# A change to a kernel

A Trainium2 kernel in Tile. Each change is traced through the code before it is run; then its result is given, and at the end why.

## The inputs

From the reference program:

~~~python
D_MODEL = 1024
BATCH = 1
SEQ = 256
DEPTH = 1
LRU_WIDTH = 512
LRU_BLOCKS = 8
LRU_BLOCK_DIM = LRU_WIDTH // LRU_BLOCKS
LRU_C = 8.0
CONV_WIDTH = 4
GDN_HEADS = 4
GDN_DK = 128
GDN_DV = 128
GDN_CHUNK = 64
SB_HEADS = 8
SB_DH = 64
SB_BLOCK = 128
GLA_HEADS = 4
GLA_DK = 128
GLA_DV = 128
GLA_GATE_RANK = 16
GLA_TAU = 16.0
GLA_CHUNK = 16
N_BRANCHES = 4
BRANCH_WIDTH = 512
N_EXPERTS = 16
N_GROUPS = 4
EXPERTS_PER_GROUP = N_EXPERTS // N_GROUPS
TOP_K = 2
D_EXPERT = 512
LN_EPS = 1e-5
NORM_EPS = 1e-6
DN_ALPHA = (2 * DEPTH) ** 0.25
DN_BETA = (8 * DEPTH) ** -0.25
IN_SPLITS = (
    LRU_WIDTH,
    3 * GDN_HEADS * GDN_DK,
    GDN_HEADS,
    GDN_HEADS,
    GDN_HEADS * GDN_DV,
    3 * SB_HEADS * SB_DH,
    GLA_HEADS * (2 * GLA_DK + GLA_DV),
    GLA_GATE_RANK,
    GLA_HEADS * GLA_DV,
    N_BRANCHES * D_MODEL,
)
D_IN = sum(IN_SPLITS)
_first_inputs = first_inputs
_narrow_inputs = first_inputs
DEPTH_2 = 2
N_MIXERS = 2
N_LAYERS_A = (DEPTH_2 + 1) // 2
def setup_inputs(seed=0):
    out = dict(first_inputs(seed))
    for name, value in second_inputs(seed + 1).items():
        if name != "x":
            out[name + "_2"] = value
    return out
def setup_inputs(seed=0):
    import zlib
    import numpy as np
    out = dict(_drawn_inputs(seed))
    spreads = {}
    factors = {'ada_b_2': 6.74,
     'pre_norm_2': 7.525,
     'post_norm_2': 8.0,
     'diff_lambda_2': 8.0,
     'diff_subln_2': 8.0}
    for name, (base, spread) in spreads.items():
        noise = np.random.default_rng([zlib.crc32(name.encode()), seed]).standard_normal(out[name].shape)
        drawn = base * np.exp(spread * noise) if base else spread * noise
        out[name] = __import__('jax').numpy.asarray(drawn.astype(out[name].dtype))
    for name, factor in factors.items():
        out[name] = (out[name] * factor).astype(out[name].dtype)
    return out
~~~

## The kernel

This version passes the check below. Parts that the changes do not touch are left out, as marked.

~~~python
import math
from contextlib import ExitStack, contextmanager
import numpy as np
import concourse.bass as bass
import concourse.bacc as bacc
import concourse.tile as tile
from concourse import mybir
from concourse.bass_utils import run_bass_kernel_spmd
from concourse.masks import make_identity
F32 = mybir.dt.float32
F32R = mybir.dt.float32r
BF16 = mybir.dt.bfloat16
I32 = mybir.dt.int32
AF = mybir.ActivationFunctionType
OP = mybir.AluOpType
PSUM = bass.MemoryType.PSUM
DRAM = bass.MemoryType.DRAM
P = 128
T = 256
D = 1024
KC = D // P
# ... lines 22 to 25 left out
def behind(tc, chain):
    with ExitStack() as c:
        for i in chain:
            c.enter_context(tc.issue_after(i))
        yield
SHIFT = {"whi": (0, 0x20, 0x08), "wlo": (0x38, 0x10, 0x30)}
class Weights:
    def __init__(self, tc, pool, n_raw=3, n_split=3, ahead=1):
        self.tc, self.nc, self.pool = tc, tc.nc, pool
        self.after = []
        self.splitting = True
        self.bufs = {"raw": n_raw, "whi": n_split, "wlo": n_split, "wex": 0, "rex": 0, "b4": 0, "wey": 0, "wez": 0, "wea": 0, "x": 0}
# ... lines 38 to 41 left out
        self.raw = {}
        self.split = {}
        self.next_dma = self.next_split = self.pos = self.low = 0
# ... lines 45 to 47 left out
        self.held = None
# ... lines 49 to 53 left out
        self.bufs[tag] = n
# ... lines 55 to 66 left out
    def _free(self, tag):
# ... lines 68 to 73 left out
        return j < (self.pos - 1 if self.slabs[j][0] == "ada" else self.low)
# ... lines 75 to 87 left out
    def _dma(self, j):
        kind, parts, a, b = self.slabs[j][:4]
        tag = self._raw_tag(j)
        if tag == "b4":
# ... lines 92 to 94 left out
            self.raw[j] = two = [self.pools[tag].tile([P, h, b], F32, name=tag, tag=tag, bufs=8) for _ in range(2)]
# ... lines 96 to 101 left out
        self.raw[j] = t
        tv = t[:, :a * b].rearrange("p (a b) -> p a b", a=a)
        with behind(self.tc, self.tenth if tag == "wez" else []):
            for sl, src in parts:
                p0, rows = sl[4] if len(sl) > 4 else 0, src.shape[0]
                ins = self.nc.sync.dma_start(out=tv[p0:p0 + rows, sl[0]:sl[1], sl[2]:sl[3]], in_=src).ins
        if j == 10:
            self.tenth = [ins]
# ... lines 110 to 112 left out
    def _split_ops(self, i):
# ... lines 114 to 120 left out
        for c0 in range(0, n, SPL):
            c1 = min(n, c0 + SPL)
            nc.scalar.activation(hi[:, c0:c1], t[:, c0:c1], AF.Copy)
            nc.vector.tensor_tensor(lo[:, c0:c1], t[:, c0:c1], hi[:, c0:c1].bitcast(F32), op=OP.subtract)
# ... lines 125 to 143 left out
    def next(self):
        while self.slabs[self.pos][0] == "ada":
            self.side(self.slabs[self.pos][4], self._take())
        return self._take()
    def side_some(self, n):
        while n and self.pos < len(self.slabs) and self.slabs[self.pos][0] == "ada":
            self.side(self.slabs[self.pos][4], self._take())
            n -= 1
    def group(self, n):
        self.held = self.pos
        r = [self.next() for _ in range(n)]
        self.held = None
        return r
    def retire(self, tag):
        assert self.hist[tag][-1][0] < self.pos
        self.bufs[tag] = 0
        return lambda shape, dt, name: self.pools[tag].tile(shape, dt, name=name, tag=tag, bufs=1)
    def hold(self):
        self.held = self.pos
    def release(self, last=False):
# ... lines 164 to 166 left out
        self.held = i + 1
        self.low = max(self.low, self.held)
# ... lines 169 to 171 left out
    def _take(self):
        i = self.pos
        self.pos += 1
        kind, parts, a, b = self.slabs[i][:4]
        self.n_used += kind == "split"
        self.low = max(self.low, i if self.held is None else self.held)
# ... lines 178 to 285 left out
def scaled(k, t, x, ss, xn):
    nc = k.nc
    r = rms(k, ss)
    k.chain = [nc.scalar.activation(xn[:, :512], x[:, t, :512], AF.Copy, scale=r).ins,
               nc.vector.tensor_scalar(xn[:, 512:], x[:, t, 512:], r, None, op0=OP.mult).ins]
    return xn
def xpose(k, t, xn, a, b, xT):
# ... lines 293 to 306 left out
    return [s.ins, v.ins]
def xsplit(k, t, xT):
    ts = slice(t * P, (t + 1) * P)
    for h in range(2):
        hs = slice(4 * h, 4 * h + 4)
        k.nc.scalar.activation(xT.h[:, hs, ts], xT.f[:, hs, ts], AF.Copy)
        k.nc.vector.tensor_tensor(xT.l[:, hs, ts], xT.f[:, hs, ts], xT.h[:, hs, ts].bitcast(F32), op=OP.subtract)
def xpose_plain(k, t, xn, xTh, xTl):
    nc = k.nc
    ts = slice(t * P, (t + 1) * P)
    for h in range(2):
# ... lines 318 to 322 left out
        c = [nc.scalar.activation(xTh[:, hs, ts], ps, AF.Copy).ins,
             nc.vector.tensor_tensor(xTl[:, hs, ts], ps, xTh[:, hs, ts].bitcast(F32), op=OP.subtract).ins]
    return c
def ln_params(nc, a, nm, t):
    for i, s in enumerate("gb"):
        src = a[f"{nm}_{s}"][0]
# ... lines 329 to 344 left out
def mixer_consts(k, cp, tp):
# ... lines 346 to 367 left out
    low = tp.tile([P, P], F32, name="low", tag="mc_low", bufs=1)
    nc.gpsimd.memset(low, 1.0)
    nc.gpsimd.affine_select(out=low, in_=low, pattern=[[-1, P]], compare_op=OP.is_gt, fill=0.0,
                            base=0, channel_multiplier=1)
    for l in range(6):
        nc.vector.scalar_tensor_tensor(k.lev[:, l], xf, float(2 << l), low, op0=OP.is_ge, op1=OP.mult)
    nc.vector.tensor_tensor(k.lev[:, 0:5], k.lev[:, 0:5], k.lev[:, 1:6], op=OP.subtract)
    k.lev0n = tp.tile([P, P], F32, name="lev0n")
    nc.gpsimd.memset(low, -1.0)
    nc.gpsimd.affine_select(out=low, in_=low, pattern=[[1, P]], compare_op=OP.is_gt, fill=0.0,
                            base=0, channel_multiplier=-1)
    nc.vector.scalar_tensor_tensor(k.lev0n, xf, 1.0, low, op0=OP.is_equal, op1=OP.mult)
# ... lines 380 to 389 left out
def mixer_slabs(w_in, w_branch, w_out):
# ... lines 391 to 397 left out
    (_, src), = parts
# ... lines 399 to 418 left out
class Mixer:
    def __init__(self, k, ctx, a, x, xTh, xTl):
# ... lines 421 to 425 left out
        self.pp = e(tc.tile_pool(name="mpers", bufs=1))
        self.tp = e(tc.tile_pool(name="mtmp", bufs=2))
# ... lines 428 to 451 left out
    def pst(self, tag, shape, bufs=2):
# ... lines 453 to 478 left out
    def conv(self, out, ps, w, nch, bias=None):
        nc = self.k.nc
        for c in range(nch):
            if bias is None:
                nc.scalar.activation(out[:, c], ps[:, c], AF.Copy, scale=w(3, c))
# ... lines 484 to 489 left out
        k, nc, pp, tp = self.k, self.k.nc, self.pp, self.tp
# ... lines 491 to 566 left out
    def gdn_in(self, later, then):
# ... lines 568 to 592 left out
        for _ in self.bg:
            pass
    def gdn_pre(self):
        k, nc, pp, tp = self.k, self.k.nc, self.pp, self.tp
# ... lines 597 to 603 left out
        nc.vector.tensor_tensor(ed, pg[:, 8:12], gcc[:, 0], op=OP.subtract)
# ... lines 605 to 609 left out
        for c in range(2):
# ... lines 611 to 613 left out
            for h in range(4):
                nc.vector.scalar_tensor_tensor(dt[:, c, h], gb[:, h], gcc[:, c, h:h + 1], k.neg, op0=OP.subtract, op1=OP.add)
# ... lines 616 to 621 left out
        for c in range(2):
            cs = slice(c * P, (c + 1) * P)
            bb = self.pst("gdn", [P, 4, P])
            for h in range(4):
                nc.tensor.transpose(bb[:, h], self.beta[:, c, h:h + 1].to_broadcast([P, P]), k.ident)
            da = self.b2([P, 4, P], "da")
            nc.vector.tensor_tensor(da, dt[:, c], bb, op=OP.mult)
# ... lines 629 to 640 left out
            nc.scalar.activation(TN[c], pt, AF.Copy)
        self.gs = dt, qd, ed, nbe, AT, TT, TN
    def gdn(self):
        k, nc, pp, tp = self.k, self.k.nc, self.pp, self.tp
        dt, qd, ed, nbe, AT, TT, TN = self.gs
        for l in range(1, 7):
            for c in range(2):
# ... lines 648 to 656 left out
                nc.vector.tensor_tensor(TT[c], TT[c], p3, op=OP.subtract)
                yield
                if l < 6:
# ... lines 660 to 662 left out
                    nc.scalar.activation(TN[c], p2, AF.Copy)
# ... lines 664 to 667 left out
        at = {}
# ... lines 669 to 706 left out
        nc.scalar.activation(oT[:, :, 0:P], po, AF.Copy)
# ... lines 708 to 711 left out
        R = self.b2([P, 4, P], "R")
# ... lines 713 to 724 left out
        nc.scalar.activation(oT[:, :, P:T], po, AF.Copy)
        self.g_o = oT
    def out_norm(self, oT, wcol, gate, yh, yl):
        k, nc, tp = self.k, self.k.nc, self.tp
        for h in range(0, 4, 2):
# ... lines 730 to 743 left out
            nc.scalar.activation(yh[:, hs], y, AF.Copy)
            nc.vector.tensor_tensor(yl[:, hs], y, yh[:, hs].bitcast(F32), op=OP.subtract)
# ... lines 746 to 751 left out
    def gla_in(self):
        nc, pp, tp = self.k.nc, self.pp, self.tp
# ... lines 754 to 756 left out
        for t, sc in ((self.lk, 1.0), (self.lq, 128 ** -0.5)):
            for s in range(2):
                ps = self.fm2()
                nc.scalar.activation(t[:, 2 * s:2 * s + 2], ps, AF.Copy, scale=sc)
# ... lines 761 to 763 left out
    def gla_gates(self):
        k, nc, pp, tp = self.k, self.k.nc, self.pp, self.tp
        bc = self.c4("l_bc")
        for hh in range(2):
# ... lines 768 to 778 left out
            nc.vector.scalar_tensor_tensor(u, u, 0.0, e, op0=OP.min, op1=OP.subtract)
# ... lines 780 to 789 left out
        nc.vector.tensor_tensor(el, lst, mid, op=OP.subtract)
# ... lines 791 to 795 left out
        nc.vector.tensor_tensor(d3, b3, mid.to_broadcast([P, 32, 32]), op=OP.subtract)
# ... lines 797 to 807 left out
    def gla(self):
        k, nc, pp, tp = self.k, self.k.nc, self.pp, self.tp
        at = self.k.b4.tile([P, 2, 4, P], F32, name="l_at", tag="b4", bufs=N4)
# ... lines 811 to 817 left out
        for c in range(2):
# ... lines 819 to 827 left out
            nc.scalar.activation(kd[:, c], pk, AF.Copy)
# ... lines 829 to 832 left out
        for c in range(2):
# ... lines 834 to 855 left out
            nc.scalar.activation(oT[:, :, c * P:(c + 1) * P], po, AF.Copy)
        self.l_o = oT
    def sb_qk(self, i):
# ... lines 859 to 862 left out
        self.k.nc.scalar.activation(t[:, 2 * s:2 * s + 2], self.fm2(), AF.Copy, scale=sc)
# ... lines 864 to 868 left out
    def sb_exp(self):
# ... lines 870 to 872 left out
        for q in range(4):
# ... lines 874 to 884 left out
            self.last = nc.scalar.activation(e, e, AF.Exp, scale=-1.0).ins
            self.zs.append(zs)
            self.sp.append(e)
    def sb(self, yh, yl):
        k, nc = self.k, self.k.nc
        with behind(k.tc, [self.last]):
            self.lru_ln()
            for e in self.sp:
                last = nc.scalar.activation(e, e, AF.Ln, bias=1.0).ins
        for q, (zs, e) in enumerate(zip(self.zs, self.sp)):
            nc.vector.scalar_tensor_tensor(e, zs, 0.0, e, op0=OP.max, op1=OP.add)
            for s in range(2):
# ... lines 897 to 899 left out
                nc.vector.tensor_tensor(zs[:, s], zs[:, s], cps, op=OP.subtract)
# ... lines 901 to 909 left out
            nc.scalar.activation(yh[:, q], po, AF.Copy)
            nc.vector.tensor_tensor(yl[:, q], po, yh[:, q].bitcast(F32), op=OP.subtract)
    def lru_in(self):
        tp = self.tp
# ... lines 914 to 919 left out
    def lru(self, yh, yl):
        k, nc, tp, xc = self.k, self.k.nc, self.tp, self.xc
# ... lines 922 to 948 left out
        nc.scalar.activation(yh, xc, AF.Copy)
        nc.vector.tensor_tensor(yl, xc, yh.bitcast(F32), op=OP.subtract)
    def merge(self, n, y, then=None):
        k, nc, tp = self.k, self.k.nc, self.tp
# ... lines 953 to 978 left out
    def run(self, later, then):
        k, nc, tp = self.k, self.k.nc, self.tp
# ... lines 981 to 1001 left out
        for _ in self.bg:
# ... lines 1003 to 1010 left out
        for c in range(0, KC, 2):
            cs = slice(c, c + 2)
            src = accs[c // 4][:, c % 4:c % 4 + 2]
            nc.scalar.activation(mh[:, cs], src, AF.Copy)
            nc.vector.tensor_tensor(ml[:, cs], src, mh[:, cs].bitcast(F32), op=OP.subtract)
def mixer_out(k, mh, ml, yps):
    nc = k.nc
    def chunk(t, i, wv):
        ts = slice(t * P, (t + 1) * P)
        wh, wl = wv
        for c, j in cj(2, i == 3):
            kc = 2 * i + c
            js = slice(j * 512, (j + 1) * 512)
            mm3(nc, yps(t, j), mh[:, kc, ts], ml[:, kc, ts], wh[:, c, js], wl[:, c, js], kc == 0, kc == KC - 1)
# ... lines 1025 to 1027 left out
def layer_norm(k, v, w, scr, ax, y, yscale, g, b, out, mid=None, scaled=None):
# ... lines 1029 to 1048 left out
    return mu, last.ins
E = 16
# ... lines 1051 to 1056 left out
def moe_slabs(wg, wu, wd):
    out = []
    raw = lambda w, r: ("raw",) + rows_slab(w, r, r + 1 * RB * P)[1:]
    for q in range(0, E, 2):
# ... lines 1061 to 1066 left out
def router_consts(k, a):
    nc, cp = k.nc, k.consts
    wr = cp.tile([P, KC, 2 * E], F32, name="wr")
# ... lines 1070 to 1073 left out
def router_bias(k, bcol, psum_tile):
    nc = k.nc
    pb = psum_tile([P, E])
    for kc in range(KC):
        nc.tensor.matmul(pb, bcol[:, kc:kc + 1].to_broadcast([P, P]), k.router[0][:, kc, 0:E], start=kc == 0, stop=kc == KC - 1)
    k.lnw = k.consts.tile([P, E], F32, name="lnw")
    nc.vector.tensor_copy(k.lnw, pb)
class Router:
    def __init__(self, k, pool, x):
# ... lines 1083 to 1085 left out
        self.fold = tile([P, E], "fold")
        k.nc.gpsimd.memset(self.fold, 0.0)
        for i in range(0, P, 32):
            k.nc.gpsimd.tensor_copy(self.fold[i:i + E], k.ident[i:i + E, i:i + E])
        self.lg = tile([P, 2, P], "rt_lg")
        self.sc, self.bi, self.sel, self.pos = (tile([P, 2, E], "rt_" + n) for n in ("sc", "bi", "sel", "pos"))
# ... lines 1092 to 1097 left out
    def logits(self, t, w):
        k, nc = self.k, self.k.nc
        xT = self.lp.tile([P, KC, P], F32, name="wT", tag="wT", bufs=1)
        for h in range(2):
# ... lines 1102 to 1105 left out
            if h:
                self.evac = nc.scalar.activation(xT[:, 4 * h:4 * h + 4], pt, AF.Copy).ins
# ... lines 1108 to 1114 left out
        self.pf = k.bank([P, E], "pf")
        self.folded = nc.tensor.matmul(self.pf, self.lg[:, t], self.fold, start=True, stop=True).ins
    def score(self, t, r):
        nc, sc = self.k.nc, self.sc[:, t]
        nc.vector.scalar_tensor_tensor(sc, self.pf, r, self.k.lnw, op0=OP.mult, op1=OP.add)
        self.last_act = nc.scalar.activation(sc, sc, AF.Sigmoid).ins
    def pick(self, t):
# ... lines 1122 to 1129 left out
        V.max(out=gm, in_=gs)
        V.memset(gm[:, 1:8], HUGE)
        V.match_replace(out=gs, in_to_replace=gm, in_values=gs, imm_value=2 * HUGE)
        V.tensor_scalar(gs, gs, HUGE, -BIG, op0=OP.is_le, op1=OP.mult)
        V.tensor_tensor(b4, b4, gs[:, 0:4].unsqueeze(2).to_broadcast([P, 4, 4]), op=OP.add)
        V.max(out=em, in_=bi)
        V.memset(em[:, 2:8], HUGE)
        V.match_replace(out=bi, in_to_replace=em, in_values=bi, imm_value=2 * HUGE)
        self.picked = V.tensor_scalar(self.sel[:, t], bi, HUGE, None, op0=OP.is_gt).ins
    def halves(self, t, xh, xl):
        x, V = self.x, self.k.nc.vector
        r = self.k.nc.scalar.activation(xh[:, t], x[:, t], AF.Copy).ins
        for c in range(0, D, 256):
            cs = slice(c, c + 256)
            V.tensor_tensor(xl[:, t, cs], x[:, t, cs], xh[:, t, cs].bitcast(F32), op=OP.subtract)
        return r
    def place(self, t):
        k, nc = self.k, self.k.nc
        pc = k.bank([P, E], "pc")
        if t:
            nc.tensor.matmul(pc, k.ones, self.sel[:, 0], start=True, stop=False)
        pe = nc.tensor.matmul(pc, k.incl, self.sel[:, t], start=t == 0, stop=True).ins
        nc.vector.tensor_tensor(self.pos[:, t], self.sel[:, t], pc, op=OP.mult)
        nc.vector.tensor_scalar(self.pos[:, t], self.pos[:, t], -1.0, None, op0=OP.add)
        self.chain = [self.last_act, pe, self.onehot(t, 0)]
    def onehot(self, t, g):
        sh = [P, 4, CAP]
        es = slice(4 * g, 4 * g + 4)
        if t == 0:
            self.G[g] = self.pool.tile([P, 2, 4, CAP], F32R, name="G", tag="G", bufs=2)
        return self.k.nc.vector.tensor_tensor(self.G[g][:, t], self.it[:, None, :].to_broadcast(sh),
                                              self.pos[:, t, es].unsqueeze(2).to_broadcast(sh), op=OP.is_equal).ins
def moe(k, ctx, a, new_x, xh, xl, yps, R, gbpool):
    nc, tc, W = k.nc, k.tc, k.W
    e_ = ctx.enter_context
    pp = e_(tc.tile_pool(name="moep", bufs=1))
    tp = e_(tc.tile_pool(name="moet", bufs=2))
    mm = k.bank
    sc, sel, pos = R.sc, R.sel, R.pos
    AX = mybir.AxisListType.X
    V = nc.vector
    tile = lambda shape, name: pp.tile(shape, F32, name=name)
    comb = pp.tile([P, 2, E], F32, name="comb")
    def weights():
        V.tensor_tensor(comb, sel, sc, op=OP.mult)
        s = tile([P, 2, 1], "ws")
        V.tensor_reduce(out=s[:, :, 0], in_=comb, op=OP.add, axis=AX)
        V.reciprocal(s, s)
        V.tensor_tensor(comb, comb, s.to_broadcast([P, 2, E]), op=OP.mult)
    NQ = E // 2
    GT = {}
    cg = tile([P, NQ], "cg")
    XG = {}
    pend, ys = [], []
    cnti = []
    def gather(q, k0=0, k1=KC):
        if k0 == 0:
            XG[q] = tp.tile([P, KC, 4, CAP], F32, name="xg", tag="xg", bufs=1)
        for kc in range(k0, k1, 2):
            pg = mm([P, 2, 4, CAP], "pgx")
            for c in range(2):
                ks = slice((kc + c) * P, (kc + c + 1) * P)
                n = 0
                for src in (xh, xl):
                    for t in range(2):
                        nc.tensor.matmul(pg[:, c], src[:, t, ks], R.G[q][:, t], start=n == 0, stop=n == 3)
                        n += 1
            if kc % 4:
                nc.vector.tensor_copy(XG[q][:, kc:kc + 2], pg)
            else:
                nc.scalar.activation(XG[q][:, kc:kc + 2], pg, AF.Copy)
    def side(q):
        G = R.G[q // 2].bitcast(F32)
        es = slice(2 * q % 4, 2 * q % 4 + 2)
        pg = mm([P, 2], "pcg")
        for t in range(2):
            nc.tensor.matmul(pg, G[:, t, es], comb[:, t, 2 * q:2 * q + 2], start=t == 0, stop=t == 1)
        for i in range(2):
            rs = slice(i * 64, (i + 1) * 64)
            nc.vector.tensor_copy(cg[rs, q:q + 1], pg[rs, i:i + 1])
        pt = mm([P, T], "pgt")
        for t in range(2):
            nc.tensor.transpose(pt[:, t * P:(t + 1) * P], G[:, t, es].rearrange("p e c -> p (e c)"), k.ident)
        GT[q] = tp.tile([P, T], F32R, name="GT", tag="GT", bufs=2)
        nc.scalar.activation(GT[q], pt, AF.Copy)
    def count():
        pn = mm([P, E], "pn")
        nc.tensor.matmul(pn, k.ones, sel[:, 0], start=True, stop=False)
        nc.tensor.matmul(pn, k.ones, sel[:, 1], start=False, stop=True)
        cnt = tile([P, 1], "cnt")
        V.tensor_reduce(out=cnt, in_=pn, op=OP.max, axis=AX)
        cnti = pp.tile([1, 1], I32, name="cnti")
        V.tensor_copy(cnti, cnt[0:1])
        return cnti
    def pair_mm(out, lh, r, c, start, stop):
        for i in range(2):
            ins = nc.tensor.matmul(out[i * 64:i * 64 + 64], lh[i], r[i][c], start=start, stop=stop, tile_position=(0, 64 * i)).ins
        return ins
    def up(q, half=None, then=None):
        xg = XG[q // 2]
        pw = [mm([P, FE], "pg"), mm([P, FE], "pu")]
        for b in range(KC // RB):
            for w in range(2):
                r = W.group(2)
                if not ys:
                    ys.append(W.retire("wey"))
                for c in range(RB):
                    kc = b * RB + c
                    last = pair_mm(pw[w], [xg[:, kc, (2 * q + i) % 4] for i in range(2)], r, c, kc == 0, kc == KC - 1)
                if half and b == 0 and w == 1:
                    half()
        if then:
            then()
        side(q)
        with behind(tc, [last]):
            scatter(0)
        h = tp.tile([P, FE], F32, name="h", tag="h", bufs=1)
        nc.scalar.activation(h, pw[0], AF.Silu)
        nc.vector.scalar_tensor_tensor(h, h, cg[:, q:q + 1], pw[1], op0=OP.mult, op1=OP.mult)
        pt = mm([P, 4, P], "pht")
        for c in range(4):
            last = nc.tensor.transpose(pt[:, c], h[:, c * P:(c + 1) * P], k.ident).ins
        with behind(tc, [last]):
            scatter(1)
        hT = tp.tile([P, 4, P], F32, name="hT", tag="hT", bufs=1)
        nc.scalar.activation(hT[:, 0:2], pt[:, 0:2], AF.Copy)
        nc.vector.tensor_copy(hT[:, 2:4], pt[:, 2:4])
        return hT
    def dn(q, hT, x):
        pd = [mm([P, 512], f"pd{j}") for j in range(2)]
        for b in range(2):
            r = W.group(2)
            for j in range(2):
                for c in range(2):
                    fc = 2 * b + c
                    pair_mm(pd[j], [hT[:, fc, i * 64:i * 64 + 64] for i in range(2)],
# ... lines 1266 to 1275 stand in the diff
            scatter(1)
    def scatter(t):
        if not pend:
            return
        q = pend.pop() if t else pend[0]
        lt_ = GT[q][:, t * P:(t + 1) * P]
        for j in range(2):
            for i in range(2):
                nc.tensor.matmul(yps(t, j), lt_, ys[0][:, j, i], start=q == i == 0, stop=q == NQ - 1 and i == 1)
    def group(g):
        for t in range(2):
            R.onehot(t, g)
    def rest():
        with behind(tc, R.chain):
            weights()
            group(1)
    with behind(tc, R.chain):
# ... lines 1293 to 1301 stand in the diff
            hT = up(q)
        dn(q, hT, x)
        if q == OVQ:
            cnti.append(count())
        if q % 2 and q + 1 < NQ:
            gather(q // 2 + 1)
            if q // 2 + 2 < NQ // 2:
                group(q // 2 + 2)
        if q == NQ - 2:
            x = new_x()
            for t in range(2):
                V.tensor_tensor(x[:, t], xh[:, t].bitcast(F32), xl[:, t].bitcast(F32), op=OP.add)
            gb = gbpool.tile([P, 2, D], F32, name="ln2gb", tag="xTh", bufs=1)
            ln_params(nc, a, "ln2", gb)
        if q == FINQ and k.late:
            k.late()
    return x, gb, tp.tile([P, D], BF16, name="lnscr", tag="hT", bufs=1)
def overflow(k, a, cnti, pos, comb, x, xT, h, w, cm):
    nc, tc = k.nc, k.tc
    n = nc.values_load(cnti[0:1, 0:1], min_val=0, max_val=T)
    w2 = w.rearrange("p (a b) n -> p a (b n)", a=2)
    with tc.If(n > CAP):
        for t in range(2):
            for g in range(0, KC, 4):
                pt = k.bank([P, 4, P], "ovt")
                for c in range(4):
                    nc.tensor.transpose(pt[:, c], x[:, t, (g + c) * P:(g + c + 1) * P], k.ident)
                nc.vector.tensor_copy(xT[:, g:g + 4, t * P:(t + 1) * P], pt)
        nc.vector.scalar_tensor_tensor(cm, pos, float(CAP), comb, op0=OP.is_ge, op1=OP.mult)
        nc.vector.tensor_scalar(cm, cm, 1.0 / ALPHA, None, op0=OP.mult)
        for e in range(E):
            for t in range(2):
                for f in range(4):
                    p2 = []
                    for nm in ("w_gate", "w_up"):
                        p2.append(k.bank([P, P], "ov" + nm))
                        for i in range(0, KC, 4):
                            nc.sync.dma_start(out=w, in_=a[nm][0][e].rearrange("(k p) n -> p k n", p=P)[:, i:i + 4, f * P:(f + 1) * P])
                            for kc in range(i, i + 4):
                                nc.tensor.matmul(p2[-1], w[:, kc - i], xT[:, kc, t * P:(t + 1) * P], start=kc == 0, stop=kc == KC - 1)
                    nc.scalar.activation(h[:, f], p2[0], AF.Silu)
                    nc.vector.tensor_tensor(h[:, f], h[:, f], p2[1], op=OP.mult)
                for j in range(4):
                    js = slice(j * 256, (j + 1) * 256)
                    py = k.bank([P, 256], "ovy")
                    for i in range(0, 4, 2):
                        nc.sync.dma_start(out=w2, in_=a["w_down"][0][e].rearrange("(k p) n -> p k n", p=P)[:, i:i + 2, js])
                        for f in range(i, i + 2):
                            nc.tensor.matmul(py, h[:, f], w2[:, f - i], start=f == 0, stop=f == 3)
                    nc.vector.scalar_tensor_tensor(x[:, t, js], py, cm[:, t, e:e + 1], x[:, t, js], op0=OP.mult, op1=OP.add)
DFF = 2752
NF = (DFF + P - 1) // P
TAIL = 4
LAST = DFF // 256 * 256
HALF = DFF - LAST - P
def ffn_slabs(wg, wu, wd):
    out = []
    for f0 in range(0, LAST, 256):
        two = [cols_slab(wg, f0, f0 + 256), cols_slab(wu, f0, f0 + 256)]
        out += [keep(v) for v in two] if f0 == 0 else two
    g, u = (w.rearrange("(k p) n -> p k n", p=P) for w in (wg, wu))
    out.append(("split", [((0, KC, 0, P + HALF), g[:, :, LAST:]), ((0, KC, P + HALF, 2 * P), u[:, :, LAST + P:])], KC, 2 * P))
    out.append(cols_slab(wu, LAST, LAST + P))
    for r0, r1 in down_order():
        out.append(rows_slab(wd, r0, r1))
    return out
def down_order():
    n = (NF + 1) // 2
    order = [(2 * P * j, min(DFF, 2 * P * (j + 1))) for j in range(n)]
    return order[:1] + order[-1:] + order[1:-1]
def ffn(k, xT, yps):
    nc, W = k.nc, k.W
    hh = k.hp.tile([P, NF, T], F32R, name="hh", tag="hh", bufs=1)
    hl = k.hp.tile([P, NF - 1, T], F32R, name="hl", tag="hl", bufs=1)
    def evac(pg, pu, fs, ts):
        n = fs.stop - fs.start
        w = ts.stop - ts.start
        sg = k.tmp.tile([P, 2, T], F32, name="sg", tag="t512", bufs=3)[:, :n, :w]
        h = k.tmp.tile([P, 2, T], F32, name="h", tag="t512", bufs=3)[:, :n, :w]
        nc.scalar.activation(sg, pg, AF.Silu)
        nc.vector.tensor_tensor(h, sg, pu, op=OP.mult)
        nc.scalar.activation(hh[:, fs, ts], h, AF.Copy)
        nc.vector.tensor_tensor(hl[:, fs, ts], h, hh[:, fs, ts].bitcast(F32), op=OP.subtract)
    W.hold()
    raw = [W.next(), W.next()]
    for t in range(2):
        ts = slice(t * P, (t + 1) * P)
        ps = [k.ybank().rearrange("p (c n) -> p c n", n=P)[:, :2] for _ in range(2)]
# ... lines 1390 to 1423 left out
    nc.scalar.activation(hh[two[1], NF - 1], h[two[1]], AF.Copy)
    nc.vector.tensor_tensor(hh[two[0], NF - 1], h[two[1]], hh[two[1], NF - 1].bitcast(F32), op=OP.subtract)
    evac(pc[:, 0:1], pu, slice(NF - 2, NF - 1), slice(0, T))
    down(k, hh, hl, yps, down_order())
def down(k, hh, hl, yps, order):
    nc, W = k.nc, k.W
    n = len(order)
    def chunk(t, i, wv):
# ... lines 1432 to 1434 left out
        for c, j in cj(nch, i == n - 1):
# ... lines 1436 to 1438 left out
            if fc == NF - 1:
                nc.tensor.matmul(yps(t, j), hh[:, fc, ts], wh[:, c, js], start=False, stop=False)
                nc.tensor.matmul(yps(t, j), hh[:, fc, ts], wl[:, c, js], start=False, stop=False)
            else:
                mm3(nc, yps(t, j), hh[:, fc, ts], hl[:, fc, ts], wh[:, c, js], wl[:, c, js],
# ... lines 1444 to 1533 left out
def rope(k, tp, v, t, cs, n):
# ... lines 1535 to 1543 left out
    nc.vector.tensor_tensor(x1, m[0], m[1], op=OP.subtract)
    nc.vector.tensor_tensor(x2, m[2], m[3], op=OP.add)
def proj_tm(k, xT, out, c0, n):
    nc = k.nc
    wh, wl = k.W.next()
    for t in range(2):
# ... lines 1550 to 1553 left out
        nc.scalar.activation(out[:, t, c0:c0 + n], ps, AF.Copy)
def proj_head(k, xT, parts):
    nc, W = k.nc, k.W
    W.hold()
    raw = [W.next() for _ in parts]
    for t in range(2):
        ts = slice(t * P, (t + 1) * P)
        for i, (out, c0, n) in enumerate(parts):
# ... lines 1562 to 1564 left out
            nc.scalar.activation(out[:, t, c0:c0 + n], ps, AF.Copy)
# ... lines 1566 to 1569 left out
def out_proj(k, oh, ol, yps):
    nc = k.nc
    def chunk(t, i, wv):
        ts = slice(t * P, (t + 1) * P)
        for c, j in cj(2, i == 3):
            kc = 2 * i + c
            js = slice(j * 512, (j + 1) * 512)
            mm3(nc, yps(t, j), oh[:, kc, ts], ol[:, kc, ts], wv[0][:, c, js], wv[1][:, c, js], kc == 0, kc == KC - 1)
# ... lines 1578 to 1592 left out
def dsa(k, ctx, a, xT, cs, yps):
    nc, tc = k.nc, k.tc
    e_ = ctx.enter_context
    pp = e_(tc.tile_pool(name="dsap", bufs=1))
    tp = e_(tc.tile_pool(name="dsat", bufs=2))
    mm = k.bank
# ... lines 1599 to 1649 left out
    for t in range(2):
# ... lines 1651 to 1653 left out
        for hh in range(2):
# ... lines 1655 to 1658 left out
            nc.scalar.activation(qT[:, 4 * hh:4 * hh + 4], pt, AF.Copy, scale=0.125)
        for g in range(4):
# ... lines 1661 to 1674 left out
            for st in range(t + 1):
# ... lines 1676 to 1681 left out
                else:
                    nc.scalar.activation(pT, pt, AF.Copy)
# ... lines 1684 to 1687 left out
            nc.scalar.activation(oh[:, gs, ts], po, AF.Copy)
            nc.vector.tensor_tensor(ol[:, gs, ts], po, oh[:, gs, ts].bitcast(F32), op=OP.subtract)
# ... lines 1690 to 1693 left out
    out_proj(k, oh, ol, yps)
def diff(k, ctx, a, xT, cs, subln, yps, layer=1):
    nc, tc = k.nc, k.tc
    e_ = ctx.enter_context
    pp = e_(tc.tile_pool(name="difp", bufs=1))
    tp = e_(tc.tile_pool(name="dift", bufs=2))
    k.hp = pp
    mm = k.bank
# ... lines 1702 to 1711 left out
    nc.vector.tensor_tensor(nlam, ls[:, 1:2], ls[:, 0:1], op=OP.subtract)
# ... lines 1713 to 1719 left out
    def qk(c, kq):
        for t in range(2):
# ... lines 1722 to 1726 left out
            if c < 1024:
                nc.scalar.activation(qT[:, b:b + 4, t * P:(t + 1) * P], pt, AF.Copy, scale=0.125)
            else:
                nc.scalar.activation(kT[:, b:b + 4, t * P:(t + 1) * P], pt, AF.Copy)
# ... lines 1731 to 1769 left out
    def values(t, hp, aT):
# ... lines 1771 to 1778 left out
        nc.scalar.activation(O[t][:, 2 * hp:2 * hp + 2], po, AF.Copy)
# ... lines 1780 to 1782 left out
    def finish(t):
# ... lines 1784 to 1787 left out
        for hh in range(2):
# ... lines 1789 to 1792 left out
            nc.scalar.activation(oh[:, hs, ts], pt, AF.Copy, scale=subs)
            nc.vector.scalar_tensor_tensor(ol[:, hs, ts], pt, subs, oh[:, hs, ts].bitcast(F32), op0=OP.mult, op1=OP.subtract)
# ... lines 1795 to 1804 left out
    out_proj(k, oh, ol, yps)
# ... lines 1806 to 1850 left out
            self.bias[name] = self.pool.tile([NR, P], F32, name="ab", tag="ab", bufs=3)
# ... lines 1852 to 1981 left out
class Kern:
# ... lines 1983 to 1985 left out
    def ytiles(self):
        y = {}
        def yps(t, j):
            if (t, j) not in y:
                y[t, j] = self.ybank()
            return y[t, j]
        return yps
    def ybank(self):
        return self.psum.tile([P, 512], F32, name="y", tag="y", bufs=4)
    def warm(self, n, ps=None):
        if ps is None:
            ps = self.bank([P, P], "warm")
        for _ in range(n):
            self.nc.tensor.matmul(ps, self.ident, self.ident, start=True, stop=True)
    def bank(self, shape, name):
        return self.psum.tile(shape, F32, name=name, tag="mm", bufs=self.nmm)
def tile_kernel(ctx, tc, a, out):
# ... lines 2003 to 2007 left out
    k.wp = e(tc.tile_pool(name="wp", bufs=1))
    k.act = e(tc.tile_pool(name="act", bufs=1))
    adp = e(tc.tile_pool(name="adp", bufs=1))
# ... lines 2011 to 2030 left out
        k.psum = c.enter_context(tc.tile_pool(name="psum0", bufs=1, space=PSUM))
# ... lines 2032 to 2042 left out
    with ExitStack() as c:
# ... lines 2044 to 2047 left out
        pos = []
        def later():
            pos.append(load_pos(k, adp, a["positions_2"]))
# ... lines 2051 to 2059 left out
    k.psum = e(tc.tile_pool(name="psum", bufs=1, space=PSUM))
    A.psum_tile = lambda s: k.bank(s, "adps")
    with moe_ctx as c:
        c.enter_context(b4)
        flat = [v.rearrange("p a b -> p (a b)").rearrange("p (t d) -> p t d", t=2) for v in (xTh, xTl)]
        R = Router(k, c.enter_context(tc.tile_pool(name="route", bufs=1)), x)
        k.W.extra("wez", c.enter_context(tc.tile_pool(name="wez", bufs=1, side="right")), NEZ)
        with ExitStack() as c1:
# ... lines 2068 to 2072 left out
            yps = k.ytiles()
            def done(t):
# ... lines 2075 to 2083 left out
                layer_norm(k, x[:, t], w, scr, x[:, t], [yps(t, 0), yps(t, 1)], 0.5 / ALPHA, gb[:, 0], gb[:, 1], x[:, t], lambda u: R.logits(t, u), scaled)
                R.place(t)
            k.tile_done = done
            mixer_out(k, xTh, xTl, yps)
# ... lines 2088 to 2096 left out
        yps = k.ytiles()
        cs = []
        def late():
            A.finish()
            A.finish_gate()
            with behind(tc, R.chain):
                cs.append(rope_tables(k, adp, pos[0]))
        k.late = late
        k.W.splitting = False
        x, gb, scr = moe(k, c, a, new_x, *flat, yps, R, k.act)
        w = k.act.tile([P, 2, D], F32, name="ln2w", tag="xTl", bufs=1)
        def ln2(t):
            return layer_norm(k, x[:, t], w[:, t], scr, x[:, t], [yps(t, 0), yps(t, 1)], 1.0 / ALPHA, gb[:, 0], gb[:, 1], x[:, t])[1]
# ... lines 2110 to 2129 left out
def packed(inp):
# ... lines 2131 to 2139 left out
    wr = np.zeros((P, KC, 2 * E), np.float32)
    wr[:, :, :E] = f("w_router").reshape(KC, P, E).transpose(1, 0, 2)
# ... lines 2142 to 2162 left out
~~~

## The check

Each version is built for the chip and then run in the instruction-level simulator with its race detector on. The run must end, and the outputs must be finite and agree with the reference within bounds. A version can fail by a data race, a semaphore race, a deadlock, NaN or inf, wrong values, a read of memory that it has not written, or a refusal by the build. The simulator fills memory that was never written with NaN and refuses most reads of bytes that still belong to an earlier tile. Tile gives a tile its slot at its first write; tiles of one tag take their slots in the order in which the code first writes them, while other ready work may be reordered; a deadlock over slots is found when the kernel is built.

## Change 1, to the kernel above

~~~diff
--- before.py
+++ after.py
@@ -1266,10 +1266,16 @@
                             [[u[:, j * 512:(j + 1) * 512] for u in v] for v in r], c, fc == 0, fc == 3)
         if q == 0:
             ys[0] = ys[0]([P, 2, 2, 512], F32R, "ys")
+        if q == NQ - 1:
+            h, w = (tp.tile([P, 4, P], F32, name="ov" + n, tag="ov" + n, bufs=1) for n in ("hT", "h"))
+            overflow(k, a, cnti[0], pos, comb, x, tp.tile([P, KC, T], F32, name="ov", tag="ov", bufs=1), h, w, tile([P, 2, E], "ovc"))
+            ov = nc.cur_bb.bb.instructions[-1]
         for j in range(2):
             yh, yl = ys[0][:, j, 0], ys[0][:, j, 1]
             nc.scalar.activation(yh, pd[j], AF.Copy)
-            nc.vector.tensor_tensor(yl, pd[j], yh.bitcast(F32), op=OP.subtract)
+            low = nc.vector.tensor_tensor(yl, pd[j], yh.bitcast(F32), op=OP.subtract).ins
+            if q == NQ - 1:
+                tc.add_manual_dep(low, ov.name, mybir.DependencyInfo(mybir.DependencyClass.NoSync, mybir.DependencyReason.DATA), reason="issue_after")
         pend.append(q)
         if q == NQ - 1:
             scatter(0)
@@ -1293,9 +1299,6 @@
         gather(0, 0, KC // 2)
     x = None
     for q in range(NQ):
-        if q == NQ - 1:
-            h, w = (tp.tile([P, 4, P], F32, name="ov" + n, tag="ov" + n, bufs=1) for n in ("hT", "h"))
-            overflow(k, a, cnti[0], pos, comb, x, tp.tile([P, KC, T], F32, name="ov", tag="ov", bufs=1), h, w, tile([P, 2, E], "ovc"))
         if q == 0:
             hT = up(q, lambda: gather(0, KC // 2, KC), rest)
         else:
~~~

### Trace

1. The diff, in order.
- In `dn`, at `q == NQ - 1`, `overflow(...)` is now called after the pair matmuls into `pd[0]` and `pd[1]`. It allocates tags `ovhT`, `ovh`, `ov` in `tp`, `ovc` in `pp`, and PSUM tag `mm`. `ov` names the last instruction of the current block.
- The subtract into `yl` keeps its instruction as `low`; for q = 7 a NoSync edge ties it to `ov`.
- In the `q` loop the old call before `up(7)` goes.

2. Names. `dn(q, hT, x)` already takes `x`; `pos`, `comb`, `cnti`, `tile`, `tp`, `a` and `k` belong to the enclosing `moe`. The new locals `h` and `w` in `dn` shadow nothing that its printed lines use, and `hT` keeps its name because only the tile's string is `"ovhT"`. NQ = 16 // 2 = 8, so the branch runs for q = 7 only.

3. Are the values there? `x` is assigned at q == NQ - 2 = 6, after `dn(6)`, and both halves are written by `V.tensor_tensor(x[:, t], ...)`. The call in `dn(7)` comes later. `cnti.append(count())` runs at q == OVQ, whose value is left out; the old call already read `cnti[0]` before `up(7)`, so OVQ is at most 6. `comb` is written by `weights()` in the first trips. Every input has its writer before the new read.

4. Does `up(7)` miss something formerly set by the If? The block writes `x`, `xT`, `h`, `w`, `cm`. `up(7)` reads `XG[3]`, weights, `GT`, `cg`, `ys[0]`; none of these is written by the block. LayerNorm reads `x` after `moe` returns, and that data dependence remains.

5. PSUM slots need counting. Tag `y` has `bufs=4`, one bank each, and the Trainium skill gives eight banks per partition, so `mm` can have at most four. The value of `nmm` is left out. With `low` held behind the If, can the block still get slots? At entry `pd[0]` and `pd[1]` are live, both read later by `yh` and `low`. `pht` was freed by the two copies into `hT`, which the pair matmuls need, and `pg`/`pu` by the Silu and the multiply.
- `ovt`: one bank, freed by its copy; four trips.
- First f: `p2` holds `ovw_gate` and `ovw_up`, so 2 + 2 = 4 banks. Silu frees one, the multiply the other.
- f = 3: the same two again.
- `ovy`: one bank, both `p2` banks being free by then.
The peak is four. Slots come from a free pool, so `pd` holding two does not block a rotation. With `nmm` = 4 it fits exactly; with three it would be a deadlock. The printed y count allows four, and nothing printed shows fewer.

6. Is there a cycle through the manual edge? `low` waits for `ov`; the If waits for `cnti`, `x`, `comb`, `pos` and slots. None of these is produced by `low`, or by the `scatter` that reads `ys`. `yh` needs only `pd` and the earlier scatters of q = 6, which `up(7)` issues and pops. The edge points one way.

7. Does NoSync leave a race? It orders issue only, and no data of `low` comes from the If. `low` reads `pd[j]` and `yh` and writes `yl`; those dependences are still tracked by Tile. The block's banks are other tiles than `pd`, and two live tiles never share a bank. So moving the If between matmul and evacuation puts no second accessor on those banks.

8. Accumulation. The `pd` groups have closed with `fc == 3`; the `yps` groups stay open across the If, in their own banks. The skill says `first_mm` clears only the bank and quadrants that are written, so the `ov` matmuls leave `y` alone.

9. Is `nc.cur_bb.bb.instructions[-1]` valid after an If? An empty block would raise an index error, and an instruction of another engine would make the edge odd. Which instruction stands last depends on the builder's internals, left out here. The argument form agrees with the described `add_manual_dep(from_inst, to_inst.name, ...)`.

10. SBUF. The four `ov` tiles keep their pools, tags, shapes and `bufs`, so the sum is unchanged. The weight DMAs inside the block use the same `w` tile, whose reuse is tracked as before.

11. Forecast: a pass. The riskiest access is the pair of `p2` banks while `pd` is live, closed by four `mm` slots and by `p2` being released before `ovy`. What remains is a slot deadlock if `nmm` were three, and the form of the last instruction after the If.

Verdict before the run: it passes the check (chance of passing: 66 in 100).

### Result

The version deadlocked.

~~~text
DeadlockException: Deadlock detected!
Tile ovt_6410 (needed by I-6409, BassTileConditionalBlock from kernel.py::1326) is waiting for a slot of tag 'mm' of pool 'psum' (bufs=4); only 2 of that tag's slots are held (by pd0_6373, pd1_6374), but this control-flow block can't start until as many are free as its body uses.
Tile rex_10784 (needed by I-10785, InstDMACopy from kernel.py::107) is waiting for a slot of tag 'rex' (without tag= or offset=, a tile's tag is its name) of pool 'rex' (bufs=1); all of that tag's slots are held by rex_6276.
Tile raw_10802 (needed by I-10803, InstDMACopy from kernel.py::107) is waiting for a slot of tag 'raw' (without tag= or offset=, a tile's tag is its name) of pool 'wp' (bufs=3); all of that tag's slots are held by raw_6306, raw_6308, raw_6334.
Tile ab_15961 (needed by I-15962, InstDMACopy from kernel.py::1855) is waiting for a slot of tag 'ab' (without tag= or offset=, a tile's tag is its name) of pool 'adp' (bufs=3); all of that tag's slots are held by ab_10886, ab_12318, ab_14529.
If the tiles on a line above must be live at the same time, raise bufs= for their tag or give some of them another tag.
  line 2162, in kernel: with tile.TileContext(nc) as tc, ExitStack() as ctx:
~~~

## Trying a fix

The first message line puts the conditional block at a wait for tag `mm` of pool `psum`, `bufs=4`: `pd0` and `pd1` hold 2 slots, and the block starts only when as many are free as its body uses. Two are free, so that count exceeds two. Step 5 let the body take banks one by one, but its count is required at entry. The change's `tc.add_manual_dep(low, ov.name, ...)` places both subtracts behind the block, yet each is the last reader of its `pd[j]`. The block waits for the subtracts and they wait for it. The `rex`, `raw` and `ab` lines are likely followers. A repair must free both `pd` banks before entry. Evacuating first does that; a fifth `mm` bank does not fit beside four `y` banks.

~~~diff
--- before.py
+++ after.py
@@ -1267,14 +1267,11 @@
         if q == 0:
             ys[0] = ys[0]([P, 2, 2, 512], F32R, "ys")
+        for j in range(2):
+            yh, yl = ys[0][:, j, 0], ys[0][:, j, 1]
+            nc.scalar.activation(yh, pd[j], AF.Copy)
+            nc.vector.tensor_tensor(yl, pd[j], yh.bitcast(F32), op=OP.subtract)
         if q == NQ - 1:
             h, w = (tp.tile([P, 4, P], F32, name="ov" + n, tag="ov" + n, bufs=1) for n in ("hT", "h"))
             overflow(k, a, cnti[0], pos, comb, x, tp.tile([P, KC, T], F32, name="ov", tag="ov", bufs=1), h, w, tile([P, 2, E], "ovc"))
-            ov = nc.cur_bb.bb.instructions[-1]
-        for j in range(2):
-            yh, yl = ys[0][:, j, 0], ys[0][:, j, 1]
-            nc.scalar.activation(yh, pd[j], AF.Copy)
-            low = nc.vector.tensor_tensor(yl, pd[j], yh.bitcast(F32), op=OP.subtract).ins
-            if q == NQ - 1:
-                tc.add_manual_dep(low, ov.name, mybir.DependencyInfo(mybir.DependencyClass.NoSync, mybir.DependencyReason.DATA), reason="issue_after")
         pend.append(q)
         if q == NQ - 1:
~~~

The copy and the subtract of each `pd[j]` now precede `overflow` and wait for nothing in it, so all four `mm` slots can be free at entry, as they could before `up(7)` in the passing kernel. The block still follows the last pair matmuls. No tile, tag or size is added. The open `y` groups lie in other banks, and LayerNorm still depends on `x`. What remains is a later slot wait that the first fault hid, perhaps among `raw`, `rex` or `ab`. Chance of passing: 82 in 100.

The patched version passed the check.

The run confirms that with both `pd` banks evacuated before `overflow` the block gets its slots; the patched version was not run on a chip. The `rex`, `raw` and `ab` waits are gone too; calling them likely followers rested partly on left-out lines. The patch cures the fault and keeps the call after the last pair matmuls in the code. It gives up the manual edge and the place before the evacuation. The move and the edge's removal were not tested apart. The message shows only that the body needs more than two slots, so it does not establish that a repair must free both `pd` banks; for a need of three, one would do.

## Why change 1 failed

The rule comes from the message, which gives it for tag `mm`: this control-flow block starts only when as many of that tag's slots are free as its body uses. The exact count is not printed. A PSUM tile gives up its slot only after its last accessor, for `pd[j]` the subtract that reads it. In the passing kernel the call stood before `up(7)`, when the `pd` tiles of q = 7 did not yet exist and no manual edge tied their readers to the block.

On a chip. The build stops while the instructions are being ordered, so no program exists and nothing reaches a chip.

The trace in hindsight. Step 5 went wrong first: "Slots come from a free pool, so `pd` holding two does not block a rotation." It added two live `p2` banks to two `pd` banks and called four a fit. Its condition for a deadlock, `nmm` of three, was too narrow, since the build deadlocked with four. Step 11 repeats both claims.

Step 6 then listed "slots" among the things the If waits for and stated that none is produced by `low`. The printed code and the diff showed otherwise: `pd` is allocated above the call, `pd[j]` is read below it, and a manual edge forbids the subtract from moving up. The edge itself points one way, but the slot release closes the cycle.

Step 9's doubt about the instruction form did not show up in the message. The patched version no longer uses that form, so its pass does not settle the doubt. Steps 2, 3 and 10 hold.

To carry over. When a Tile `If` stands between a tile's first write and its last read, an edge keeps that read behind the block, and the block's body uses the same tag, count that tag's slots held at entry against all the slots its body is charged for, and treat each slot release as something the pinned reader produces.
